# A change to a kernel

A Trainium2 kernel in raw Bass. Each change is traced through the code before it is run; then its result is given, and at the end why.

## The inputs

From the reference program:

~~~python
D_MODEL = 2048
BATCH = 1
SEQ = 512
DEPTH = 2
W_CONV = D_MODEL // 2
HEAD_DIM = 64
N_Q_HEADS = (D_MODEL // 2) // HEAD_DIM
N_KV_HEADS = N_Q_HEADS // 4
GQA_GROUP = N_Q_HEADS // N_KV_HEADS
W_ATT = N_Q_HEADS * HEAD_DIM
W_KV = N_KV_HEADS * HEAD_DIM
W_MIX = W_CONV + W_ATT
IN_SPLITS = [W_CONV, W_CONV, W_CONV, W_ATT, W_KV, W_KV, W_ATT]
W_IN = sum(IN_SPLITS)
CONV_WIDTH = 31
CONV_PAD = CONV_WIDTH // 2
WINDOW = 128
BLK = 128
NUM_BUCKETS = 32
MAX_DISTANCE = 128
PLE_DIM = 256
EPS = 1e-6
NEG = -1e30
DEPTH_2 = 1
N_MIXERS = 3
NORM_EPS = 1e-6
NEG_INF = -1e30
TINY = 1e-30
Q_BLOCK = 128
N_BUCKETS = 32
BUCKET_MAX_DIST = 2048
N_BIAS_HEADS = 16
LRU_WIDTH = D_MODEL
LRU_BLOCKS = 8
LRU_BLOCK_W = LRU_WIDTH // LRU_BLOCKS
CONV_W = 4
LRU_C = 8.0
DIL_PATTERNS = ((128, 1), (512, 4), (2048, 16))
N_DIL = len(DIL_PATTERNS)
DIL_HEADS = 16
DIL_HEAD_DIM = 64
DIL_WIDTH = DIL_HEADS * DIL_HEAD_DIM
DIL_IN_COLS = N_DIL * 3 * DIL_WIDTH + DIL_WIDTH
NSA_HEADS = 16
WIN = 512
def setup_inputs(seed=0):
    out = dict(first_inputs(seed))
    for name, value in second_inputs(seed + 1).items():
        if name != "x":
            out[name + "_2"] = value
    return out
def setup_inputs(seed=0):
    import zlib
    import numpy as np
    out = dict(_drawn_inputs(seed))
    spreads = {}
    factors = {'norm_g': 5.199,
     'conv_b': 3.633,
     'cln_g': 6.242,
     'cln_b': 6.936,
     'sink': 8.0,
     'pe_g': 15.867,
     'a_b_r_2': 40.429,
     'a_b_i_2': 8.0,
     'a_conv_b_2': 2.743}
    for name, (base, spread) in spreads.items():
        noise = np.random.default_rng([zlib.crc32(name.encode()), seed]).standard_normal(out[name].shape)
        drawn = base * np.exp(spread * noise) if base else spread * noise
        out[name] = jnp.asarray(drawn.astype(out[name].dtype))
    for name, factor in factors.items():
        out[name] = (out[name] * factor).astype(out[name].dtype)
    return out
~~~

## The kernel

This version passes the check below. Parts that the changes do not touch are left out, as marked.

~~~python
import concourse.bass as bass
from concourse import mybir
from contextlib import ExitStack, contextmanager
D = 2048
S = 512
P = 128
NT = D // P
DEPTH = 2
WC = D // 2
CT = WC // P
DH = 64
HQ, HKV, GQ = 16, 4, 4
TAPS = 31
MID = TAPS // 2
BLK = 128
NB = S // BLK
PK = 2
# ... lines 18 to 22 left out
UW = UT * P
RING = 4
WARM = 4
LOW_PARTS = 4
A_U, KV_U, Z_U, OUT_U, PE_U, PG_U = 48, 8, 32, 32, 4, 32
# ... lines 28 to 30 left out
OUT0 = Z0 + Z_U
PE0 = OUT0 + OUT_U
# ... lines 33 to 45 left out
PAIRS = HQ // 2 * NB
BLOCKS = (1, 2, 0, 3)
# ... lines 48 to 53 left out
W_FG, W_PRE, W_POST, W_CB, W_BR, W_BI, W_LAM, W_CW = (16 * i for i in range(8))
# ... lines 55 to 58 left out
class Steps:
    def __init__(self, eng, sem):
        self.eng, self.sem, self.base, self.n = eng, sem, 0, 0
    def did(self, ins):
        ins.then_inc(self.sem, 1)
        self.n += 1
    def settle(self, back=0):
        self.eng.wait_ge(self.sem, self.base + (self.n - back))
    @contextmanager
    def loop(self, lo, hi, per):
        base, n = self.base, self.n
        with self.eng.Fori(lo, hi) as i:
            self.base, self.n = base + (i * per + (n - lo * per) if per else n), 0
            yield i
            assert self.n == per, (self.n, per)
        self.base, self.n = base, n + per * (hi - lo)
# ... lines 75 to 80 stand in the diff
def build(nc, x, pin, lvec, vec2, relb, onehot, band, eye, w, out):
    F, R32 = mybir.dt.float32, mybir.dt.float32r
    ACT, ALU = mybir.ActivationFunctionType, mybir.AluOpType
    ctx = ExitStack()
    with ctx:
        def sb(name, cols, dt=F):
            return ctx.enter_context(nc.sbuf_tensor(name, [P, cols], dt))
        def sem(name):
            return ctx.enter_context(nc.semaphore(name))
        def tl(buf, t):
            return buf[:, bass.ds(t * S, S)]
        H = sb("H", NT * S)
        AR = 0
        PT = 2
        VT, KT, QT = 4, 6, 8
        XC = 8
        XH = sb("XH", NT * S, R32)
        XL = sb("XL", NT * S, R32)
        raw = sb("raw", RING * UW)
        WH = sb("WH", RING * UW, R32)
        WL = sb("WL", RING * UW, R32)
        Y = sb("Y", NT * S)
        a2 = sb("a2", 6 * S)
        T = sb("T", 6 * S)
        acc = sb("acc", S)
        rs = sb("rs", S)
        ident = sb("ident", P)
        ones = sb("ones", P, R32)
# ... lines 109 to 111 left out
        sm = sb("sm", 2 * 24)
        eps = sb("eps", 1)
        praw = a2[:, 0:PK * S]
        XCH0, XCL0, XCH1, XCL1 = (nc.alloc_sbuf_tensor_at(n, [P, 2 * S], R32, offset=nc.lookup_mloc(H).addr + (XC + 2 * i) * S * 4)
                                  for i, n in enumerate(("XCH0", "XCL0", "XCH1", "XCL1")))
        XCH, XCL = (XCH0, XCH1), (XCL0, XCL1)
        PH, PL = (nc.alloc_sbuf_tensor_at(n, [P, PK * S], R32, offset=nc.lookup_mloc(a2).addr + (1 + i) * PK * S * 4)
                  for i, n in enumerate(("PH", "PL")))
        SPLIT = nc.alloc_sbuf_tensor_at("SPLIT", [P, 2 * S], R32, offset=nc.lookup_mloc(T).addr + 4 * S * 4)
        banks = [ctx.enter_context(nc.psum_tensor(n, [P, S], F))
                 for n in ("acc0", "acc1", "att", "stat", "sc0", "sc1", "tr0", "tr1")]
        G, VB, N, SC, TR = banks[0:2], banks[2], banks[3], banks[4:6], banks[6:8]
        FOUR = banks[4:8]
# ... lines 125 to 128 left out
        def e_tile(t):
            return tl(T, 2 + t) if t < 4 else tl(a2, t - 4) if t < 6 else tl(Y, t - 6)
        NEAR = slice(BLK - 1, 3 * BLK)
        X_LEAD = 11
        def sum_part(k, low):
            if k >= 4 * DEPTH:
                return tl(PL if low else PH, k - 4 * DEPTH)
            return tl(SPLIT, low)
# ... lines 137 to 143 stand in the diff
                c = (10 + 3 * hh if b == 1 else 6 + 3 * hh) * BLK
                return (H if b == 1 else a2)[:, c:c + 3 * BLK]
            if b == 3 and hh:
# ... lines 147 to 165 stand in the diff
        wh_ready = sem("wh_ready")
        wl_ready = sem("wl_ready")
        w_used = sem("w_used")
        x_in = [sem(f"x_in{c}") for c in range(8)]
        lead_in = [sem(f"lead_in{s}") for s in range(2)]
        lead_high = sem("lead_high")
        lead_low = sem("lead_low")
# ... lines 173 to 187 left out
        y_ready = sem("y_ready")
        xh_ready = sem("xh_ready")
        xl_ready = sem("xl_ready")
# ... lines 191 to 210 left out
        v_ready = sem("v_ready")
        z_th = sem("z_th")
        scores_done = sem("scores_done")
        scores_taken = sem("scores_taken")
        exp_done = sem("exp_done")
        probs_ready = sem("probs_ready")
        tr_done = sem("tr_done")
# ... lines 218 to 223 stand in the diff
        e_out = sem("e_out")
        esq_ready = sem("esq_ready")
        esum_ready = sem("esum_ready")
        g_th = sem("g_th")
        fvar_ready = sem("fvar_ready")
        xc_ready = sem("xc_ready")
        xch_ready = sem("xch_ready")
# ... lines 231 to 247 left out
        def _(sp):
            def load(v, s):
                sp.dma_start(raw[:, s * UW:(s + 1) * UW],
                             w[bass.ds(v, 1)].rearrange("a p n -> (a p) n")).then_inc(raw_in[s], 16)
            def units(first, lo, hi, order=(0, 1, 2, 3)):
                with sp.Fori(0, (hi - lo) // RING) as i:
                    for s in range(RING):
                        sp.wait_ge(wl_ready, first + (i * RING + (lo + s + 1)))
                        load(first + (i * RING + (lo + order[s] + RING)), s)
            def pair_units(first, lo, hi):
                units(first, lo, hi, (0, 2, 1, 3))
            def gate_order(g):
                return (0, 1, 2, 3, 4) if g == 0 else (1, 0, 2, 3, 4)
            def h_dma(c, store, first=False):
                part = slice(c * 4 * S, (c + 1) * 4 * S)
                if store:
                    sp.dma_start(h_spill[:, part], H[:, part]).then_inc(h_out[c], 16)
                else:
                    sp.dma_start(H[:, part], x[:, part] if first else h_spill[:, part]).then_inc(h_in[c], 16)
            def load_bias(t):
                c = 3 * S
                sp.dma_start(a2[:, c:c + 6 * BLK].rearrange("p (g k) -> p g k", g=2),
                             bias_dram[2 * t:2 * t + 2].rearrange("g q k -> q g k")).then_inc(bias_in, 16)
            def load_x(c):
                part = slice(X_PARTS[c][0] * S, X_PARTS[c][1] * S)
                sp.dma_start(H[:, part], x[:, part]).then_inc(x_in[c], 16)
            def load_half(v, s, h, done):
                sp.dma_start(raw[:, s * UW + h * UW // 2:s * UW + (h + 1) * UW // 2],
# ... lines 276 to 290 left out
            sp.dma_start(T[0:32, 2 * S:2 * S + HQ], relb).then_inc(relb_in, 16)
            sp.dma_start(T[0:32, 0:S], onehot).then_inc(relb_in, 16)
            sp.dma_start(T[0:HQ, S:2 * S], band).then_inc(relb_in, 16)
            sp.dma_start(lv[:, :], lvec[0]).then_inc(lv_in, 16)
            sp.dma_start(ident[:, :], eye).then_inc(ident_in, 16)
            for s in range(RING):
                sp.wait_ge(wl_ready, s + 1)
                load(RING + s, s)
            for ly in range(DEPTH):
                u0 = ly * LAYER_U
                if ly:
                    sp.wait_ge(hsum_ready, ly * NT + NT)
                    sp.dma_start(lv[:, :], lvec[ly]).then_inc(lv_in, 16)
                units(u0, 4, 8)
                if ly == 0:
                    sp.wait_ge(line_ready, 1)
                    sp.dma_start(line_dram.ap(), T[0:HQ, 2 * S:3 * S]).then_inc(line_out, 16)
                    sp.wait_ge(line_out, 16)
                    sp.dma_start(bias_dram, bass.AP(line_dram, P - 1, [[S, HQ], [-1, P], [1, 3 * BLK]])).then_inc(line_out, 16)
                units(u0, 8, 12)
                sp.wait_ge(line_out, 32)
                load_bias(0)
                units(u0, 12, Z0 + NB)
                for t in range(1, CT):
                    sp.wait_ge(scores_taken, ly * (2 * PAIRS) + 2 * NB * t)
                    load_bias(t)
                    if t < CT - 1:
                        units(u0, Z0 + NB * t, Z0 + NB * (t + 1))
                pair_units(u0, OUT0 - RING, OUT0)
# ... lines 320 to 329 stand in the diff
                units(u0, PE0 - RING, PG0 + 12)
                for c in range(4):
                    sp.wait_ge(h_ready, ly * NT + 4 * (c + 1))
                    h_dma(c, True)
                    if c < 2:
                        units(u0, PG0 + 12 + 8 * c, PG0 + 20 + 8 * c)
                    elif c == 2:
                        pair_units(u0, LAYER_U - RING, LAYER_U)
                        units(u0, LAYER_U, LAYER_U + RING)
            units(B0, 4, RG0 - RING - B0)
            for c in range(2):
                sp.wait_ge(h_out[c], DEPTH * 16)
                h_dma(c, False)
            for n in range(GROUPS * GROUP_U):
                sp.wait_ge(wl_ready, RG0 - RING + n + 1)
                load(RG0 + n // GROUP_U * GROUP_U + gate_order(n // GROUP_U)[n % GROUP_U], n % RING)
            pair_units(B0, WO0 - RING - B0, WO0 - B0)
            units(B0, WO0 - B0, WO0 - B0 + 2 * RING)
            sp.wait_ge(y2_ready, NT)
            for c in range(2, 4):
                sp.wait_ge(h_out[c], DEPTH * 16)
                h_dma(c, False)
            sp.dma_start(praw, pin[DEPTH]).then_inc(p_in, 16)
            units(B0, WO0 - B0 + 2 * RING, WP0 - B0)
            pair_units(B0, WP0 - B0, WG0 - B0)
            units(B0, WG0 - B0, UNITS - B0 - RING)
            for lo, hi in ((0, 4), (4, 8), (8, 12), (12, 14), (14, 15)):
                sp.wait_ge(o_ready, hi)
                sp.dma_start(out[:, lo * S:hi * S], H[:, lo * S:hi * S]).then_inc(out_sent, 16)
            for h in range(2):
                sp.wait_ge(o_ready, NT + h)
                c = slice((NT - 1) * S + h * S // 2, (NT - 1) * S + (h + 1) * S // 2)
                sp.dma_start(out[:, c], H[:, c]).then_inc(out_sent, 16)
            sp.wait_ge(out_sent, 7 * 16)
        @block.gpsimd
        def _(pool):
            def lows(lo, hi):
                with pool.Fori(lo // RING, hi // RING) as i:
                    for s in range(RING):
                        pool.wait_ge(wh_ready, i * RING + (s + 1))
                        for k in range(LOW_PARTS):
                            c = slice(s * UW + k * UW // LOW_PARTS, s * UW + (k + 1) * UW // LOW_PARTS)
                            part = pool.tensor_tensor(WL[:, c], raw[:, c], WH[:, c].bitcast(F), ALU.subtract)
                        part.then_inc(wl_ready, 1)
            def low_part(s, k):
                c = slice(s * UW + k * UW // LOW_PARTS, s * UW + (k + 1) * UW // LOW_PARTS)
                return pool.tensor_tensor(WL[:, c], raw[:, c], WH[:, c].bitcast(F), ALU.subtract)
# ... lines 377 to 391 left out
        def _(act):
            def high(s):
                c = slice(s * UW, (s + 1) * UW)
                act.activation(WH[:, c], raw[:, c], ACT.Copy).then_inc(wh_ready, 1)
# ... lines 396 to 407 left out
            def xhigh(t, src, scale=1.0):
                act.activation(tl(XH, t), src, ACT.Copy, scale=scale).then_inc(xh_ready, 1)
            def root(dst, count, mean):
                act.wait_ge(stat_done, count)
                act.activation(dst, N[:, :], ACT.Sqrt, bias=eps[:, 0:1], scale=mean).then_inc(root_ready, 1)
            def split_high(k):
                act.activation(sum_part(k, 0), whole_sum(k), ACT.Copy).then_inc(sum_high, 1)
            def norm_col(n, t):
                return v2[:, bass.ds(n * NT + (W_NORM + t), 1)]
            act.dma_start(v2[:, :], vec2).then_inc(vec2_in, 16)
            act.wait_ge(tile_out, 1)
            act.activation(sm[:, 0:1], eps[:, 0:1], ACT.Copy)
            def half_high(s, h):
                c = slice(s * UW + h * UW // 2, s * UW + (h + 1) * UW // 2)
                act.wait_ge(raw_in[s] if h else lead_in[s], 16)
                act.activation(WH[:, c], raw[:, c], ACT.Copy).then_inc(wh_ready if h else lead_high, 1)
# ... lines 424 to 432 left out
            for t in range(NT):
                for c, (lo, hi) in enumerate(X_PARTS):
                    if t == lo:
                        act.wait_ge(x_in[c], 16)
                xhigh(t, tl(H, t), v2[:, W_NORM + t:W_NORM + t + 1])
# ... lines 438 to 446 left out
            for t in range(3, NT):
# ... lines 448 to 450 left out
                elif t in (12, 14):
                    prep(0, 2 + (t - 12) // 2)
            act.wait_ge(norm_ready, 1)
            for ly in range(DEPTH):
# ... lines 455 to 482 left out
                for t in range(CT):
# ... lines 484 to 486 left out
                    act.activation(tl(T, t % 2), tl(Y, t), ACT.Square).then_inc(ysq_ready, 1)
# ... lines 488 to 494 left out
                def values_out(j):
                    act.wait_ge(vtr_done, ly * 2 + (j + 1))
                    act.activation(H[:, VT * S:(VT + 2) * S].rearrange("p (t c) -> p t c", t=NB)[:, :, j * P:(j + 1) * P],
                                   TR[j][:, :].rearrange("p (t c) -> p t c", t=NB), ACT.Copy).then_inc(v_ready, 1)
                def exps(t):
                    st = sm[:, 24 * (t % 2):24 * (t % 2) + 24]
                    for c, b in enumerate(BLOCKS):
                        for hh in range(2):
                            k = 4 * hh + c
                            act.wait_ge(scores_taken, ly * (2 * PAIRS) + (2 * NB * t + 2 * c + hh + 1))
                            act.activation(pbuf(b, hh), pbuf(b, hh), ACT.Exp, scale=-1.0, bias=st[:, k:k + 1],
                                           accum_out=st[:, 8 + k:9 + k])
                    for hh in range(2):
# ... lines 508 to 528 stand in the diff
                        if u % 2 == 1:
                            j = u // 2
                            act.wait_ge(tile_out, n0 + (N_Z + j + 1 + 2))
                            act.activation(tl(T, 2 + j % 2), tl(T, j % 2), ACT.Tanh).then_inc(z_th, 1)
                        elif u // 2 < CT:
                            act.wait_ge(ln_ready, ly * CT + (u // 2 + 1))
                            act.activation(tl(T, 5), tl(Y, u // 2), ACT.Tanh).then_inc(ln_th, 1)
                        if u == Z_U - 2:
# ... lines 537 to 550 stand in the diff
                preps(u0, OUT0 + 16, PE0)
                for t in range(NT):
                    if t % 4 == 3:
                        prep(u0, PE0 + t // 4)
                    else:
                        act.wait_ge(e_done, ly * 12 + (t // 4 * 3 + t % 4 + 1))
                    act.activation(tl(Y, t), FOUR[t % 4][:, :], ACT.Copy, scale=0.5).then_inc(e_out, 1)
                    if t == 0:
                        act.wait_ge(tile_out, n0 + (N_PG + 2))
                    xhigh(t, tl(H, t))
                act.wait_ge(e_out, ly * NT + NT)
                for t in range(NT):
# ... lines 563 to 566 left out
                    act.activation(tl(T, 2 + t % 2), tl(Y, t), ACT.Square).then_inc(esq_ready, 1)
# ... lines 568 to 575 left out
                def square(t):
# ... lines 577 to 579 left out
                    if ly == DEPTH - 1:
                        if t:
                            act.wait_ge(fsum_ready, t)
                        act.activation(tl(T, 5), tl(H, t), ACT.Square,
                                       scale=v2[:, W_FG + t:W_FG + t + 1]).then_inc(fsq_ready, 1)
# ... lines 585 to 587 left out
                for t in range(2, NT):
                    prep(u0, PG0 + 2 * t)
                    square(t - 1)
                    if t == NT - 1:
                        for k in range(UT):
                            xhigh(k, tl(H, k), norm_col(ly + 1, k))
# ... lines 594 to 598 left out
                for k in range(UT, UT + 3):
                    xhigh(k, tl(H, k), norm_col(ly + 1, k))
                square(NT - 1)
                for k in range(UT + 3, NT - 1):
                    xhigh(k, tl(H, k), norm_col(ly + 1, k))
                xhigh(NT - 1, tl(H, NT - 1), norm_col(ly + 1, NT - 1))
            def xc_high(g):
                for m in range(2):
                    act.wait_ge(xc_ready, 2 * g + m + 1)
                    act.activation(tl(XCH[g % 2], m), tl(Y, 2 * g + m), ACT.Copy).then_inc(xch_ready, 1)
# ... lines 609 to 618 left out
            act.activation(rs[:, :], tl(T, 4), ACT.Sqrt, bias=eps[:, 0:1], scale=1.0 / D).then_inc(root_ready, 1)
            preps(B0, 4, 16)
            act.wait_ge(lam_ready, 1)
            act.activation(T[:, 4 * S:4 * S + NT], T[:, 4 * S:4 * S + NT], ACT.Exp, scale=-1.0).then_inc(lam_exp, 1)
# ... lines 623 to 627 left out
            for g in range(GROUPS):
# ... lines 629 to 637 left out
                for q, dst in ((0, la), (1, ti)):
                    for m in range(2):
# ... lines 640 to 642 left out
                        act.activation(dst(m), FOUR[2 * q + m][:, :], ACT.Tanh, scale=0.5,
# ... lines 644 to 650 left out
                for m in range(2):
                    act.activation(la(m), la(m), ACT.Tanh, scale=-1.0).then_inc(lru_exp, 1)
# ... lines 653 to 685 left out
            act.activation(PH[:, :], praw, ACT.Copy).then_inc(ph_ready, 1)
            osquares(4, 8)
            def e_evict(t):
# ... lines 689 to 696 left out
                act.activation(e_tile(t), E_BANKS[t % 4][:, :], ACT.Copy, scale=0.5).then_inc(e_out, 1)
            def h2_high(t):
                act.wait_ge(h2_ready, t + 1)
                if t % 2 == 0:
                    xhigh(t, TR[t // 2 % 2][:, :])
                    act.activation(tl(H, t), TR[t // 2 % 2][:, :], ACT.Copy).then_inc(h_copied, 1)
# ... lines 703 to 732 left out
        def _(dve):
# ... lines 734 to 739 left out
            def xlow(t, src, count, scale=1.0):
                dve.wait_ge(xh_ready, count)
                stt(tl(XL, t), src, scale, tl(XH, t).bitcast(F), ALU.mult, ALU.subtract).then_inc(xl_ready, 1)
            def split_low(k):
                dve.wait_ge(sum_high, k + 1)
                dve.tensor_tensor(sum_part(k, 1), whole_sum(k), sum_part(k, 0).bitcast(F), ALU.subtract).then_inc(sum_low, 1)
# ... lines 746 to 749 left out
            dve.memset(tl(Y, 0), 0.0).then_inc(warm, 1)
# ... lines 751 to 769 left out
            dve.memset(ones[:, :].bitcast(F), 1.0).then_inc(ones_ready, 1)
# ... lines 771 to 774 left out
            dve.tensor_tensor(VB[:, :], VB[:, :], rs[:, :], ALU.add).then_inc(hsum_ready, 1)
            dve.wait_ge(norm_ready, 1)
            for ly in range(DEPTH):
                u0 = ly * LAYER_U
                n0 = ly * LAYER_N
                x0 = ly * (3 * NT)
# ... lines 781 to 792 left out
                def channels(i, first):
                    for h in range(2):
# ... lines 795 to 800 left out
                        glu_bank = TR[1] if first and h == 1 else TRIO[0]
# ... lines 802 to 815 left out
                        for k, j in enumerate(side):
# ... lines 817 to 821 left out
                            if k == 18:
# ... lines 823 to 825 left out
                                stt(tl(H, t + QT), TRIO[2][:, :], -DH ** -0.5, rs[:, :],
# ... lines 827 to 830 left out
                        did(dve.tensor_tensor(VB[:, :], VB[:, :], y, ALU.add))
# ... lines 832 to 836 left out
                dve.memset(sm[:, 0:1], 0.0).then_inc(ysum_ready, 1)
                for j in range(2):
# ... lines 839 to 841 left out
                    dve.tensor_tensor(tl(H, KT + j), G[j][:, :], rs[:, :], ALU.mult).then_inc(tile_out, 1)
                dve.wait_ge(stat_done, ly * 4 + 2)
                did(dve.tensor_scalar(tl(T, 4), N[:, :], 1.0 / WC, None, ALU.mult))
                settle()
                for t in range(CT):
                    dve.tensor_tensor(tl(Y, t), tl(Y, t), tl(T, 4), ALU.subtract).then_inc(yc_ready, 1)
                def vsum(t):
                    part = (VB, SC[0])[t % 2]
# ... lines 850 to 856 left out
                    else:
# ... lines 858 to 860 left out
                        dve.tensor_tensor(VB[:, :], VB[:, :], acc[:, :], ALU.add).then_inc(vsum_ready, 1)
# ... lines 862 to 873 left out
                def ln(t):
                    settle()
                    did(stt(tl(Y, t), tl(Y, t), lv[:, V_LG + t:V_LG + t + 1], tl(T, 4), ALU.mult, ALU.mult))
                    settle()
                    dve.tensor_scalar(tl(Y, t), tl(Y, t), lv[:, V_LB + t:V_LB + t + 1], 0.5, ALU.add,
                                      ALU.mult).then_inc(ln_ready, 1)
                def swish(t):
                    dve.wait_ge(ln_th, ly * CT + (t + 1))
                    did(stt(tl(Y, t), tl(T, 5), 1.0, tl(Y, t), ALU.add, ALU.mult))
                def scores(t):
                    st = sm[:, 24 * (t % 2):24 * (t % 2) + 24]
                    dve.wait_ge(bias_in, ly * (16 * CT) + 16 * (t + 1))
                    for c, b in enumerate(BLOCKS):
                        n = keys_of(b)[1] * BLK
                        for hh in range(2):
                            k = 4 * hh + c
                            h = V_SINK + 2 * t + hh
                            off = 3 * S + hh * 3 * BLK + (BLK if b == 0 else 0)
                            dve.wait_ge(scores_done, ly * (2 * PAIRS) + (2 * NB * t + (2 * c + 2 if c < 2 else 2 * NB)))
                            dve.tensor_tensor_reduce(pbuf(b, hh), sbank(b, hh), a2[:, off:off + n], 1.0,
                                                     lv[:, h:h + 1], ALU.add, ALU.min, st[:, k:k + 1]).then_inc(scores_taken, 1)
                def finish(t):
                    st = sm[:, 24 * (t % 2):24 * (t % 2) + 24]
# ... lines 897 to 925 stand in the diff
                        if u % 2 == 0:
                            if u >= 2:
                                silu(j - 1)
                            if j < CT:
                                ln(j)
                        else:
# ... lines 932 to 935 left out
                        if u == Z_U - 2:
                            for t in range(CT):
                                xlow(t, tl(Y, t), x0 + (NT + t + 1))
                    if n % 3 == 0:
                        if n:
                            att_out(n // 3 - 1)
                        if n // 3 < CT:
# ... lines 943 to 951 stand in the diff
                        dve.wait_ge(h_in[c], ly * 16 + 16)
                    taken(i * 8 + (OUT0 + j // 2 * 4 + 3 + j % 2))
                    dve.tensor_tensor(tl(H, t), tl(H, t), OUT_BANKS[j][:, :], ALU.add).then_inc(tile_out, 1)
                with chain.loop(0, 2, 0) as i:
                    for j in range(4):
                        add_out(i, j)
                dve.wait_ge(ph_ready, ly + 1)
                dve.tensor_tensor(PL[:, :], praw, PH[:, :].bitcast(F), ALU.subtract).then_inc(pl_ready, 1)
# ... lines 960 to 963 left out
                for t in range(NT):
                    xlow(t, tl(H, t), x0 + (2 * NT + t + 1))
                for t in range(NT):
                    dve.wait_ge(esq_ready, ly * NT + (t + 1))
                    if t == 0:
                        dve.tensor_copy(VB[:, :], tl(T, 2)).then_inc(esum_ready, 1)
                    else:
                        dve.wait_ge(esum_ready, ly * NT + t)
                        dve.tensor_tensor(VB[:, :], VB[:, :], tl(T, 2 + t % 2), ALU.add).then_inc(esum_ready, 1)
                split_low(4 * ly + 3)
                ers, es, fs = N, TR[0], TR[1]
# ... lines 975 to 977 left out
                def scaled(t):
                    if t:
                        dve.wait_ge(h_ready, ly * NT + t)
                    did(stt(es[:, :], tl(Y, t), lv[:, V_PEG + t:V_PEG + t + 1], ers[:, :], ALU.mult, ALU.mult))
# ... lines 982 to 987 left out
                def sums(t):
                    dve.wait_ge(hsq_ready, ly * NT + (NT + t + 1))
                    if t == 0:
                        dve.tensor_copy(VB[:, :], tl(T, 2)).then_inc(hsum_ready, 1)
                    else:
                        dve.wait_ge(hsum_ready, ly * NT + (NT + t))
                        dve.tensor_tensor(VB[:, :], VB[:, :], tl(T, 2 + t % 2), ALU.add).then_inc(hsum_ready, 1)
# ... lines 995 to 1001 left out
                def next_low(t):
                    xlow(t, tl(H, t), x0 + (3 * NT + t + 1), col(v2, ly * NT + (W_NORM + NT + t)))
# ... lines 1004 to 1006 left out
                did(dve.reciprocal(ers[:, :], rs[:, :]))
# ... lines 1008 to 1041 left out
            did(dve.tensor_tensor(tl(T, 4), VB[:, :], rs1, ALU.mult))
# ... lines 1043 to 1151 left out
            def otile(t, j, bank, first=False, last=False, wait_all=True):
# ... lines 1153 to 1156 left out
                if first:
                    dve.tensor_copy(VB[:, :], tl(T, j)).then_inc(osum_ready, 1)
                else:
                    dst = acc if last else VB
                    dve.tensor_tensor(dst[:, :], VB[:, :], tl(T, j), ALU.add).then_inc(osum_ready, 1)
                dve.tensor_scalar(tl(Y, t), bank[:, :], col(v2, t + W_POST), None, ALU.mult).then_inc(tile_out, 1)
# ... lines 1163 to 1171 left out
            dve.tensor_tensor(PL[:, :], praw, PH[:, :].bitcast(F), ALU.subtract).then_inc(pl_ready, 1)
# ... lines 1173 to 1181 left out
            for t in range(NT):
# ... lines 1183 to 1187 left out
                if t >= 4 and t % 2 == 0:
                    dve.wait_ge(h_copied, t // 2 - 1)
                    dve.wait_ge(xl_ready, xb + 2 * NT + t - LAG)
                settle()
                dst = TR[t // 2 % 2][:, :] if t % 2 == 0 else tl(H, t)
                dve.tensor_tensor(dst, VB[:, :], tl(Y, t), ALU.add).then_inc(h2_ready, 1)
# ... lines 1194 to 1199 left out
            dve.wait_ge(xl_ready, xb + 3 * NT)
# ... lines 1201 to 1229 left out
        def _(pe):
# ... lines 1231 to 1235 left out
            def unit(u, s, half, bank, x_first=None):
                pe.wait_ge(wl_ready, u + 1)
                for k in range(UT):
                    kt = half * UT + k
                    if x_first is not None:
                        pe.wait_ge(xl_ready, x_first + (kt + 1))
                    last = three(bank[:, :], s, k, tl(XH, kt), tl(XL, kt), kt == 0, kt == NT - 1)
                last.then_inc(w_used, 1)
            def pair_unit(u, s, half, two, x_first):
                pe.wait_ge(wl_ready, u + 2)
                for k in range(UT):
# ... lines 1247 to 1255 left out
                    if x_first is not None:
                        pe.wait_ge(xl_ready, x_first + (kt + 1))
# ... lines 1258 to 1279 left out
            def whole_stat():
                pe.matmul(N[:, :], ones[:, :].bitcast(F), acc[:, :], start=True, stop=True).then_inc(stat_done, 1)
# ... lines 1282 to 1286 left out
            for _ in range(WARM):
                pe.matmul(TR[1][:, :], tl(Y, 0)[:, 0:P], tl(Y, 0), start=True, stop=True)
            def embed(first, n, sums, to=FOUR):
                for t in range(NT):
# ... lines 1291 to 1295 left out
                    elif sums is not None and t >= 2:
                        pe.wait_ge(tile_out, NB0 + 48 + t - 1)
                    for k in range(PK):
                        last = three(to[c][:, :], j, PK * c + k, tl(PH, k), tl(PL, k), k == 0, k == PK - 1)
                    last.then_inc(e_done if c < 3 else w_used, 1)
# ... lines 1301 to 1303 left out
            def lead_pair(half):
                for k in range(UT):
                    part, new = k * LOW_PARTS // UT, k * LOW_PARTS % UT == 0
                    kt = half * UT + k
                    first, final = kt == 0, kt == NT - 1
                    cols = [slice((2 * half + b) * UW + k * P, (2 * half + b) * UW + (k + 1) * P) for b in range(2)]
                    pe.wait_ge(xh_ready, kt + 1)
                    for b in range(2):
                        if k == 0 or (half == 0 and k == UT // 2):
                            if half == 0 and k == 0:
                                pe.wait_ge(lead_high, b + 1)
                            else:
                                pe.wait_ge(wh_ready, half * 2 + b + 1)
                        pe.matmul(G[b][:, :], WH[:, cols[b]], tl(XH, kt), start=first, stop=False)
                    for b in range(2):
                        if new and part < LOW_PARTS - 1:
                            pe.wait_ge(lead_low, half * 2 * (LOW_PARTS - 1) + 2 * part + b + 1)
                        elif new:
                            pe.wait_ge(wl_ready, half * 2 + b + 1)
                        pe.matmul(G[b][:, :], WL[:, cols[b]], tl(XH, kt), start=False, stop=False)
                    pe.wait_ge(xl_ready, kt + 1)
                    for b in range(2):
                        last = pe.matmul(G[b][:, :], WH[:, cols[b]], tl(XL, kt), start=False, stop=final)
                        if k == UT - 1:
                            last.then_inc(w_used, 1)
            for ly in range(DEPTH):
                u0 = ly * LAYER_U
                n0 = ly * LAYER_N
                x0 = ly * (3 * NT)
# ... lines 1333 to 1339 left out
                if ly:
                    pair_unit(u0, 0, 0, G, x0)
                    pair_unit(u0 + 2, 2, 1, G, x0)
# ... lines 1343 to 1347 left out
                if ly == 0:
# ... lines 1349 to 1352 left out
                    pe.matmul(TR[0][0:HQ, NEAR], T[0:32, 2 * S:2 * S + HQ], T[0:32, NEAR], start=True, stop=True).then_inc(line_mm, 1)
                    unit(6, 2, 0, TR[1])
                    unit(7, 3, 1, TR[1])
# ... lines 1356 to 1373 left out
                def turn_values():
                    pe.wait_ge(tile_out, n0 + (N_Z + 2))
                    for j in range(2):
                        for t in range(NB):
                            c = slice(t * P, (t + 1) * P)
                            last = pe.transpose(TR[j][:, c], tl(H, PT + j)[:, c], ident[:, :])
                        last.then_inc(vtr_done, 1)
                def scores(t):
# ... lines 1382 to 1411 stand in the diff
                        v, k = kt // UT, kt % UT
                        if kt % NT == 0:
                            pe.wait_ge(tile_out, n0 + (N_Z + kt // NT + 1))
                        if k == 0:
                            pe.wait_ge(wl_ready, u0 + (Z0 + v + 1))
                        last = three(G[kt // NT % 2][:, :], v % RING, k, tl(XH, kt % NT), tl(XL, kt % NT),
                                     kt % NT == 0, kt % NT == NT - 1)
                        if k == UT - 1:
                            last.then_inc(w_used, 1)
                        if kt == 2:
                            turn_values()
                    if n % 3 == 0:
                        if n:
# ... lines 1425 to 1432 stand in the diff
                        pair_unit(u0 + (i * 8 + (OUT0 + 4 * h)), 0, 0, OUT_BANKS[2 * h:2 * h + 2], x0 + NT if h == 0 else None)
                        pair_unit(u0 + (i * 8 + (OUT0 + 4 * h + 2)), 2, 1, OUT_BANKS[2 * h:2 * h + 2], x0 + NT if h == 0 else None)
                pe.wait_ge(tile_out, n0 + (N_OUT + 16))
                pe.wait_ge(pl_ready, ly + 1)
                embed(u0 + PE0, ly, None)
                pe.wait_ge(tile_out, n0 + (N_PG + 2))
                quad_tile(n0 + N_PG, u0 + PG0, 0, x0 + 2 * NT)
# ... lines 1440 to 1452 left out
            stat(4 * DEPTH + 1, VB)
# ... lines 1454 to 1456 left out
            for g in range(GROUPS):
                u = RG0 + GROUP_U * g
                n = NB0 + 16 + 2 * g
                def gates(j):
# ... lines 1461 to 1466 left out
                    for c in range(4):
                        for q in range(2):
                            last = three(FOUR[c][:, :], (u + j) % RING, 2 * c + q, tl(XCH[g % 2], q), tl(XCL[g % 2], q), q == 0, q == 1)
                    last.then_inc(w_used, 1)
# ... lines 1471 to 1501 left out
def units_of(a):
    k, n = a.shape
    return a.reshape(k // P, P, n // P, P).transpose(2, 1, 0, 3).reshape(n // P, P, 2, UW).transpose(0, 2, 1, 3).reshape(-1, P, UW)
def embed_units(a):
    return a.reshape(PK, P, 4, 4, P).transpose(2, 1, 3, 0, 4).reshape(4, P, UW)
def gate_units(r, i):
    import numpy as np
    both = np.stack([r, i], 1)
    return both.reshape(8, 2, 2, P, 2, P).transpose(0, 3, 1, 4, 2, 5).reshape(8, P, UW)
def heads(a, axis):
    import numpy as np
    shape = list(a.shape)
    b = np.moveaxis(a, axis, 0).reshape(2, 2, GQ, DH, -1).swapaxes(1, 2).reshape(shape[axis], -1)
    return np.moveaxis(b.reshape([shape[axis]] + shape[:axis] + shape[axis + 1:]), 0, axis)
def pairs(a):
    return a.reshape(*a.shape[:-1], 2, 2, GQ).swapaxes(-1, -2).reshape(a.shape)
def columns(a):
    return a.reshape(-1, P).T
def wide(a):
    return a.T.reshape(-1, P, a.shape[0]).transpose(1, 0, 2).reshape(P, -1)
def distance_tables():
    import numpy as np
    buckets, far = 32, 128
    rel = np.arange(-2 * BLK + 1, 2 * BLK)
    half = buckets // 2
    n = np.abs(rel)
    exact = half // 2
    large = exact + (np.log(np.maximum(n, 1) / exact) / np.log(far / exact) * (half - exact)).astype(np.int32)
# ... lines 1530 to 1584 left out
~~~

## The check

Each version is built for the chip and then run in the instruction-level simulator with its race detector on. The run must end, and the outputs must be finite and agree with the reference within bounds. A version can fail by a data race, a semaphore race, a deadlock, NaN or inf, wrong values, a read of memory that it has not written, or a refusal by the build. The simulator fills memory that was never written with NaN and refuses most reads of bytes that still belong to an earlier tile. The race detector takes semaphore waits and drains, with what follows from them, as order. Queue order serves between TensorE's matmuls and transposes, except in the row-tile case below; on another engine it does not order a compute instruction's write after an earlier compute instruction's read, whatever the distance. It also counts as data races, when nothing orders them, two engines on one PSUM bank and 32-partition quadrant, reads included; two matmuls from different row tiles of one tiling mode into one bank and quadrant; and two Pool instructions in which different Q7 cores both read or both write the same 16 partitions, the cores being counted from each operand's start partition. A wait on an engine's compute instruction covers its earlier compute instructions. Most reads of SBUF or PSUM bytes last written under another tensor's name are refused, padding included.

## Change 1, to the kernel above

~~~diff
--- before.py
+++ after.py
@@ -75,6 +75,17 @@
 def keys_of(b):
     lo = max(0, b - 1)
     return lo, min(NB, b + 2) - lo
+HB = BLK // 2
+def near_keys(b, half):
+    q = b * BLK + half * HB
+    return max(0, q - BLK), min(S, q + HB + BLK)
+QB = BLK // 4
+GROUPS_OF = S // QB
+def value_steps(i):
+    def seen(k):
+        near = [b for b in range(NB) if abs(4 * b + i - k) <= 4]
+        return k, near[0], near[-1] + 1
+    return [seen((i + s) % GROUPS_OF) for s in (12, 0, *range(1, 12), 13, 14, 15)]
 def queries_of(kb):
     lo, n = keys_of(kb)
     return (0, 2, 5, 8)[kb], lo, n
@@ -137,7 +148,9 @@
         def whole_sum(k):
             return (TR[1] if k == 4 * DEPTH + 1 else VB)[:, :]
         X_PARTS = ((0, 1), (1, 2), (2, 4), (4, 6), (6, 8), (8, 10), (10, 12), (12, 16))
-        TX = [H[:, 0:10 * BLK], nc.alloc_sbuf_tensor_at("TX1", [P, 10 * BLK], F, offset=nc.lookup_mloc(Y).addr + 15 * S * 4)[:, :]]
+        TXT = (H, nc.alloc_sbuf_tensor_at("TX1", [P, 10 * BLK], F, offset=nc.lookup_mloc(Y).addr + 15 * S * 4))
+        TXW = (NT * S, 10 * BLK)
+        TX = [TXT[0][:, 0:10 * BLK], TXT[1][:, :]]
         assert nc.lookup_mloc(a2).addr == nc.lookup_mloc(Y).addr + NT * S * 4
         def pbuf(b, hh):
             if b in (1, 2):
@@ -147,19 +160,29 @@
                 return acc[:, 0:2 * BLK]
             c = (18 + 2 * hh if b == 0 else 22) * BLK
             return a2[:, c:c + 2 * BLK]
-        def turned(kb, hh):
-            o, _, n = queries_of(kb)
-            return TX[hh][:, o * BLK:(o + n) * BLK]
-        def turned_of(b, hh):
-            lo, n = keys_of(b)
-            o = queries_of(lo)[0] + b - queries_of(lo)[1]
-            return TX[hh].rearrange("p (j q) -> p j q", q=BLK)[:, o:o + 2 * n - 1:2, :]
+        def turned(hh, k, b0, b1):
+            o, lo, n = queries_of(k // 4)
+            c = o * BLK + (k % 4 * n + b0 - lo) * QB
+            return TX[hh][:, c:c + (b1 - b0) * QB]
+        def turned_to(hh, b, kb, blocks):
+            o, lo, n = queries_of(kb)
+            nxt = queries_of(kb + 1) if blocks == 2 else (o, lo, n)
+            step = (nxt[0] - o) * BLK + (lo - nxt[1]) * QB
+            return bass.AP(TXT[hh], o * BLK + (b - lo) * QB, [[TXW[hh], P], [step, blocks], [n * QB, 4], [1, QB]])
+        def att_part(t, i):
+            return tl(H, QT + t).rearrange("p (b i q) -> p b i q", i=4, q=QB)[:, :, i, :]
+        def value_part(g, k):
+            if g == 0:
+                return Y, (CT * S + k * P)
+            return (Y, 12 * S + k * P) if k < 12 else (H, VT * S + (k - 12) * P)
         def sbank(b, hh):
             if b in (1, 2):
                 return (SC, (VB, N))[b - 1][hh][:, 0:3 * BLK]
             c = 0 if b == 0 else 2 * BLK
             return TR[hh][:, c:c + 2 * BLK]
         h_spill = nc.dram_tensor("h_spill", [P, NT * S], F).ap()
+        v_dram = nc.dram_tensor("v_spill", [P, 2 * S], F)
+        VALUE_BANKS = (VB, N, TR[0], TR[1])
         line_dram = nc.dram_tensor("bias_line", [HQ, S], F)
         bias_dram = nc.dram_tensor("bias_band", [HQ, P, 3 * BLK], F).ap()
         raw_in = [sem(f"raw_in{s}") for s in range(RING)]
@@ -218,6 +241,10 @@
         pt_ready = sem("pt_ready")
         pv_done = sem("pv_done")
         att_ready = sem("att_ready")
+        att_far = sem("att_far")
+        v_out = sem("v_out")
+        vr_in = [sem(f"vr_in{g}") for g in range(2)]
+        recip_ready = sem("recip_ready")
         ph_ready = sem("ph_ready")
         pl_ready = sem("pl_ready")
         e_done = sem("e_done")
@@ -320,10 +347,12 @@
                 pair_units(u0, OUT0, OUT0 + RING)
                 sp.wait_ge(y_ready, ly * NT + NT)
                 for c in range(4):
+                    if c == 2:
+                        pair_units(u0, OUT0 + RING, OUT0 + 8)
+                        sp.wait_ge(xl_ready, ly * (3 * NT) + 2 * NT)
                     if ly:
                         sp.wait_ge(h_out[c], ly * 16)
                     h_dma(c, False, ly == 0)
-                pair_units(u0, OUT0 + RING, OUT0 + 8)
                 sp.wait_ge(pv_done, ly * CT + CT)
                 sp.dma_start(praw, pin[bass.ds(ly, 1)].rearrange("a p n -> (a p) n")).then_inc(p_in, 16)
                 pair_units(u0, OUT0 + 8, PE0 - RING)
@@ -508,21 +537,35 @@
                         sink = act.activation(st[:, 16 + 4 * hh:20 + 4 * hh], st[:, 4 * hh:4 * hh + 4], ACT.Exp,
                                               bias=der[:, 2 * t + hh:2 * t + hh + 1])
                     sink.then_inc(exp_done, 1)
-                def probs_out(t):
-                    base = ly * (2 * PAIRS) + 2 * NB * t
-                    for hh in range(2):
-                        for b in (0, 3):
-                            act.wait_ge(tr_done, base + 2 * hh + 2)
-                            act.activation(turned_of(b, hh), sbank(b, hh).rearrange("p (k q) -> p k q", q=BLK),
-                                           ACT.Copy).then_inc(pt_ready, 1)
-                    for b in (1, 2):
+                def far_out(t):
+                    act.wait_ge(pv_done, ly * CT + (t + 1))
+                    for i in (2, 3):
+                        act.activation(att_part(t, i), VALUE_BANKS[i][:, 0:BLK].rearrange("p (b q) -> p b q", q=QB),
+                                       ACT.Copy).then_inc(att_far, 1)
+                def norms(t):
+                    act.wait_ge(recip_ready, ly * CT + (t + 1))
+                    st = sm[:, 24 * (t % 2):24 * (t % 2) + 24]
+                    for c, b in enumerate(BLOCKS):
                         for hh in range(2):
-                            act.wait_ge(tr_done, base + (2 * b + hh + 3))
-                            act.activation(turned_of(b, hh), sbank(b, hh).rearrange("p (k q) -> p k q", q=BLK),
-                                           ACT.Copy).then_inc(pt_ready, 1)
+                            k = 8 + 4 * hh + c
+                            act.activation(pbuf(b, hh), pbuf(b, hh), ACT.Copy, scale=st[:, k:k + 1]).then_inc(probs_ready, 1)
+                def value_copies():
+                    act.wait_ge(v_out, ly * 16 + 16)
+                    for g in range(2):
+                        for i in range(4):
+                            for kb0, kb1 in ((0, 4),) if g == 0 else ((0, 3), (3, 4)):
+                                buf, c = value_part(g, 4 * kb0)
+                                act.dma_start(buf[i * QB:(i + 1) * QB, c:c + (kb1 - kb0) * S].rearrange("p (k c) -> p k c", c=P),
+                                              bass.AP(v_dram, kb0 * BLK * 2 * P + g * P,
+                                                      [[2 * P, QB], [QB * 2 * P, 4 * (kb1 - kb0)], [1, P]])).then_inc(vr_in[g], 16)
                 values_out(0)
                 values_out(1)
+                act.wait_ge(v_ready, ly * 2 + 2)
+                act.dma_start(bass.AP(v_dram, 0, [[2 * P, P], [BLK * 2 * P, NB], [1, 2 * P]]),
+                              H[:, VT * S:(VT + 2) * S].rearrange("p (k c) -> p k c", k=NB)).then_inc(v_out, 16)
                 for n, ended in enumerate(UNITS_AT):
+                    if n % 3 == 2:
+                        norms(n // 3)
                     for u in ended:
                         if u < Z_U - 1:
                             prep(u0, Z0 + u)
@@ -537,14 +580,17 @@
                             act.wait_ge(y_ready, ly * NT + CT)
                             for t in range(CT):
                                 xhigh(t, tl(Y, t))
-                    if n % 3 == 0 and n // 3 < CT:
-                        exps(n // 3)
-                    elif n % 3 == 2:
-                        probs_out(n // 3)
+                    if n % 3 == 0:
+                        if n:
+                            far_out(n // 3 - 1)
+                        if n // 3 < CT:
+                            exps(n // 3)
+                    if n == 0:
+                        value_copies()
                 prep(u0, OUT0 - 1)
                 for t in range(CT, NT):
                     act.wait_ge(y_ready, ly * NT + (t + 1))
-                    xhigh(t, tl(Y, t))
+                    xhigh(t, tl(H, QT + t - CT))
                 preps(u0, OUT0, OUT0 + 16)
                 act.wait_ge(p_in, ly * 16 + 16)
                 act.activation(PH[:, :], praw, ACT.Copy).then_inc(ph_ready, 1)
@@ -897,29 +943,31 @@
                     dve.wait_ge(exp_done, ly * CT + (t + 1))
                     did(dve.tensor_tensor(st[:, 8:16], st[:, 8:16], st[:, 16:24], ALU.add))
                     settle()
-                    did(dve.reciprocal(st[:, 8:16], st[:, 8:16]))
-                    settle()
-                    for hh in range(2):
-                        for c in (2, 3):
-                            k = 8 + 4 * hh + c
-                            pb = pbuf(BLOCKS[c], hh)
-                            dve.tensor_scalar(pb, pb, st[:, k:k + 1], None, ALU.mult).then_inc(probs_ready, 1)
-                    for c in (0, 1):
+                    dve.reciprocal(st[:, 8:16], st[:, 8:16]).then_inc(recip_ready, 1)
+                def block_turns(t):
+                    base = ly * (2 * PAIRS) + 2 * NB * t
+                    if t:
+                        dve.wait_ge(pv_done, ly * CT + t)
+                    for c, b in enumerate(BLOCKS):
                         for hh in range(2):
-                            k = 8 + 4 * hh + c
-                            pb = pbuf(BLOCKS[c], hh)
-                            dve.tensor_scalar(pb, pb, st[:, k:k + 1], None, ALU.mult).then_inc(probs_ready, 1)
+                            dve.wait_ge(probs_ready, base + 2 * c + hh + 1)
+                            for kb, blocks in {0: ((0, 1), (1, 1)), 1: ((0, 1), (1, 2)), 2: ((1, 2), (3, 1)), 3: ((2, 1), (3, 1))}[b]:
+                                m = (kb - keys_of(b)[0]) * BLK
+                                last = dve.transpose(turned_to(hh, b, kb, blocks), pbuf(b, hh)[:, m:m + blocks * BLK])
+                            last.then_inc(pt_ready, 1)
                 def att_out(t):
                     dve.wait_ge(pv_done, ly * CT + (t + 1))
-                    dve.tensor_copy(tl(H, QT + t), TR[0][:, :]).then_inc(att_ready, 1)
+                    for i in (0, 1):
+                        dve.tensor_copy(att_part(t, i), VALUE_BANKS[i][:, 0:BLK].rearrange("p (b q) -> p b q", q=QB)).then_inc(att_ready, 1)
                 def silu(j):
                     dve.wait_ge(z_th, ly * NT + (j + 1))
                     did(stt(tl(T, j % 2), tl(T, 2 + j % 2), 1.0, tl(T, j % 2), ALU.add, ALU.mult))
                     if j >= CT:
-                        dve.wait_ge(att_ready, ly * CT + (j - CT + 1))
+                        dve.wait_ge(att_ready, 2 * (ly * CT + (j - CT + 1)))
+                        dve.wait_ge(att_far, 2 * (ly * CT + (j - CT + 1)))
                     settle()
-                    dve.tensor_tensor(tl(Y, j), tl(Y, j) if j < CT else tl(H, QT + j - CT), tl(T, j % 2),
-                                      ALU.mult).then_inc(y_ready, 1)
+                    y = tl(Y, j) if j < CT else tl(H, QT + j - CT)
+                    dve.tensor_tensor(y, y, tl(T, j % 2), ALU.mult).then_inc(y_ready, 1)
                 for n, ended in enumerate(UNITS_AT):
                     for u in ended:
                         j = u // 2
@@ -943,9 +991,11 @@
                             scores(n // 3)
                     elif n % 3 == 1:
                         finish(n // 3)
+                    else:
+                        block_turns(n // 3)
                 silu(NT - 1)
                 for t in range(CT, NT):
-                    xlow(t, tl(Y, t), x0 + (NT + t + 1))
+                    xlow(t, tl(H, QT + t - CT), x0 + (NT + t + 1))
                 def add_out(i, j):
                     t = i * 4 + j
                     for c in range(4):
@@ -1382,30 +1432,30 @@
                     for b in BLOCKS:
                         if b == 0 and t == 0:
                             pe.wait_ge(v_ready, ly * 2 + 2)
+                        elif b == 2:
+                            pe.wait_ge(att_ready, 2 * (ly * CT + t))
                         elif b == 0:
-                            pe.wait_ge(att_ready, ly * CT + t)
-                        lo, nk = keys_of(b)
+                            pe.wait_ge(att_far, 2 * (ly * CT + t))
                         for hh in range(2):
                             r = slice(hh * DH, (hh + 1) * DH)
-                            pe.matmul(sbank(b, hh), tl(H, QT + t)[r, b * BLK:(b + 1) * BLK],
-                                      tl(H, KT + t // GQ)[r, lo * BLK:(lo + nk) * BLK],
-                                      start=True, stop=True).then_inc(scores_done, 1)
-                def turn(t):
-                    base = ly * (2 * PAIRS) + 2 * NB * t
-                    for k, (b, hh) in enumerate(((0, 0), (3, 0), (0, 1), (3, 1), (1, 0), (1, 1), (2, 0), (2, 1))):
-                        pe.wait_ge(probs_ready, base + k + 1)
-                        for m in range(keys_of(b)[1]):
-                            c = slice(m * BLK, (m + 1) * BLK)
-                            last = pe.transpose(sbank(b, hh)[:, c], pbuf(b, hh)[:, c], ident[:, :])
-                        last.then_inc(tr_done, 1)
+                            for c in range(2):
+                                k0, k1 = near_keys(b, c)
+                                q0, o = b * BLK + c * HB, keys_of(b)[0] * BLK
+                                last = pe.matmul(sbank(b, hh)[c * HB:(c + 1) * HB, k0 - o:k1 - o], tl(H, QT + t)[r, q0:q0 + HB],
+                                                 tl(H, KT + t // GQ)[r, k0:k1], start=True, stop=True)
+                            last.then_inc(scores_done, 1)
                 def values(t):
                     pe.wait_ge(pt_ready, ly * (2 * PAIRS) + 2 * NB * (t + 1))
-                    for kb, b0, b1 in ((1, 0, 3), (2, 3, 4), (2, 1, 3), (0, 0, 2), (3, 2, 4)):
-                        lo = queries_of(kb)[1]
-                        for hh in range(2):
-                            v0 = VT * S + kb * 2 * P + (2 * (t // GQ) + hh) * DH
-                            last = pe.matmul(TR[0][hh * DH:(hh + 1) * DH, b0 * BLK:b1 * BLK], H[:, v0:v0 + DH],
-                                             turned(kb, hh)[:, (b0 - lo) * BLK:(b1 - lo) * BLK], start=kb == 1, stop=kb == 3)
+                    if t % GQ == 0:
+                        pe.wait_ge(vr_in[t // GQ], 64 * (1 + t // GQ) * (ly + 1))
+                    for n, each in enumerate(zip(*(value_steps(i) for i in range(4)))):
+                        for i, (k, b0, b1) in enumerate(each):
+                            rows = slice(i * QB, (i + 1) * QB)
+                            buf, c = value_part(t // GQ, k)
+                            for hh in range(2):
+                                last = pe.matmul(VALUE_BANKS[i][hh * DH:(hh + 1) * DH, b0 * QB:b1 * QB],
+                                                 buf[rows, c + hh * DH:c + (hh + 1) * DH], turned(hh, k, b0, b1)[rows, :],
+                                                 start=n == 0, stop=n == GROUPS_OF - 1)
                     last.then_inc(pv_done, 1)
                 for n in range(Z_STEPS):
                     for kt in range(Z_CUTS[n], Z_CUTS[n + 1]):
@@ -1425,8 +1475,6 @@
                             values(n // 3 - 1)
                         if n // 3 < CT:
                             scores(n // 3)
-                    elif n % 3 == 2:
-                        turn(n // 3)
                 with pe.Fori(0, NT // 4) as i:
                     for h in range(2):
                         pe.wait_ge(tile_out, n0 + (i * 4 + (N_OUT + 2 * h)))
~~~

### Trace

1. The diff, in order.
 - Helpers: `near_keys` (key span of a 64-query half), `value_steps` (16 key groups of 32 keys per query group i).
 - TX1 is kept as a tensor. `turned` and `turned_to` index TX by key group. `att_part`, `value_part`, DRAM `v_spill` and `VALUE_BANKS = (VB, N, TR[0], TR[1])` are new.
 - Semaphores `att_far`, `v_out`, `vr_in[2]`, `recip_ready`.
 - SP: H tiles 8-15 reload after `xl_ready` 2*NT, with OUT loads moved ahead.
 - ACT: `probs_out` replaced by `norms`, `far_out`, a value spill and `value_copies`; `xhigh` of attention from H.
 - DVE: `finish` ends at the reciprocal; `block_turns` transposes; `att_out` copies two banks; `silu` works in place in H.
 - PE: scores by halves, `turn` removed, values in 32-row tiles.

2. Does the DVE transpose give the layout that `turned` reads? It turns 32x32 blocks, so row group i keeps queries 4b+i, and its rows become keys within a 32-key group. `turned_to` writes key group c at `n * QB * c`, offset `(b - lo) * QB`. `turned` reads `o * BLK + (k % 4 * n + b0 - lo) * QB`: the same place.

3. Two-block form, b=1, kb=1: start 2*128+32=288. kb=2 starts at 5*128+0=640. The difference is 352, and `step` = 3*128-32 = 352. For b=2: 320 and 672, again 352. n is 3 on both. The one-block form has step 0 with count 1. Sources for b=1 are `m`=0 (one block) and 128 (two), for b=2 0 (two) and 256 (one), all inside the 3-block pbuf. All 10 blocks of each TX are filled. The output is 4-D against a 2-D input with equal counts. The Trainium skill gives the DVE transpose as SBUF to SBUF in 32x32 blocks with both dims ÷32, but does not say what the builder asks of a 4-D output against a 2-D input.

4. Do `value_steps` cover everything? s=12 gives k=12+i, blocks 2..3 for every i. s=0 gives k=i, blocks 0..1. So the first two steps touch all four 32-column pieces. `start=n == 0` clears bits in the bank for quadrants 2hh and 2hh+1 only; step two finds clear bits and overwrites; all later steps add. A wrap, i=3 and s=13, gives k=0, |4b+3|<=4, block 0. Skipped pairs differ by 5 groups or more, distance at least 129, outside the 128 window. Block ranges stay inside `queries_of(k//4)`: k=3, b=2, i=0 differs by 5 and is skipped.

5. Row tiles: row group i writes only `VALUE_BANKS[i]`, so different row tiles of the value matmuls never meet in one bank. Scores use rows of hh into banks chosen by hh; blocks 0 and 3 share TR[hh] with the same row tile. Halves c use partitions 0-63 and 64-127. Start partitions 0/32/64/96 for the 32-row value operands, and 0/64 for the 64-row score operands and outputs, are legal.

6. Unwritten score columns: b=1, half 0 writes columns 0..319, while DVE reads 0..383. Columns 320..383 for queries 128..191 lie at distance 129 or more and carry the mask bias, so finite old contents vanish beside it. Are they ever unwritten? TR banks were filled by `turn_values`. SC[0] and VB take `vsum`, and N takes the stat, full width; b=2 leaves its gaps in VB and N. `SC[1]`'s earlier writer is in lines left out; `FOUR` and `TRIO` tiles are full width. b=0 leaves 192..255 and b=3 leaves the first 64, both beyond distance 128.

7. Spill: source [p, kb, 256], DRAM row (kb*128+p)*256, 131072 elements, equal to P*2*S. It waits `v_ready` ly*2+2. Copies wait `v_out` ly*16+16, then read 32 rows at pitch 256 and groups at 8192. g=0: 4 DMAs, 64. g=1: 8 DMAs, 128. PE waits `64 * (1 + g) * (ly + 1)`, the full totals. Destinations are Y tiles 8..11, Y 12..14 and H tile 4. TX1 starts at Y tile 15, so nothing overlaps. H tile 4's old data was read by the spill, closed by `v_out`. Attention output no longer goes to Y 8..15, so Y values survive.

8. Layer 1 reuse of Y 8..14: layer 0's embed tiles there were read by DVE and ACT before `h_ready`. ACT has since waited for DVE and PE through `vtr_done`, which follows `tile_out`.

9. ACT `norms(t)` reads reciprocals after `recip_ready`; DVE waited `exp_done`, which also orders ACT's own exp writes before the in-place scaling. Counts: `probs_ready` in BLOCKS order is 2c+hh+1, as `block_turns` waits. `pt_ready` gives 8 per t, and PE waits 8(t+1).

10. Write after read on DVE: scores(t+1) rewrites pbuf that the transposes read. Between them `att_out(t)` waits `pv_done`, and PE waited `pt_ready`. TX reuse is closed by `pv_done` in `block_turns`. The sm half: scores(t+2) follows DVE's wait for all `probs_ready` of t; ACT exps(t+2) follows `scores_taken`.

11. PSUM turnover: values(t-1) writes the banks after `pt_ready`, past every DVE score read. scores(t), b=2, waits `att_ready` 2*(ly*CT+t), b=0 waits `att_far` at the same number, and b=1 uses SC, which values never touch. ACT reads TR while DVE reads VB and N: different banks.

12. Does moving the ACT work deadlock? At n=3t+1 DVE signals recip; at 3t+2 ACT scales, then DVE transposes after its ended units; at 3t+3 PE runs values, DVE and ACT evacuate, and PE continues scores. n=24 runs `far_out(7)` and `att_out(7)` before `silu(15)`. No cycle appears.

13. SP: after H tiles 0..7, `pair_units(OUT0 + RING, OUT0 + 8)` needs `wl_ready` up to OUT0+8. Units OUT0+4..7 were loaded earlier, and their slots free when PE finishes the h=0 pairs, which need only XH/XL. `add_out` waits all four `h_in`, but PE's first two pairs do not. So SP proceeds, meets `xl_ready` 2*NT and loads tiles 8..15. That wait also protects in-place attention in H, since each xlow waited for xhigh.

14. Can the first OUT pair overwrite a bank that `far_out(7)` or `att_out(7)` still reads? Its kt=0 waits only for `wl_ready`, early xh and xl tiles and `tile_out` N_OUT. `OUT_BANKS` is left out, so its first pair cannot be named. The second pair waits N_OUT+2 and comes behind the first pair's `xl_ready` waits for all 16 tiles, so after silu(15), hence after `att_far`.

15. Weighing: no certain fault appears. The residual risks are the shape of the transpose at build and the unseen OUT_BANKS. The riskiest new access is values into VB, N and TR beside the next scores, closed by `pe.wait_ge(att_far, 2 * (ly * CT + t))` and its `att_ready` partner. The forecast is a pass.

Verdict before the run: it passes the check (chance of passing: 75 in 100).

### Result

The version passed the check. It also gave the right result on a Trainium2 chip.

## Why change 1 passed

A near version failed with a semaphore race:

~~~text
SemaphoreRace: PE (I-10952) waits for semaphore $175 vr_in >= 64, which can be met by Activation (I-1700) (incremented it to 16), Activation (I-1701) (incremented it to 32), Activation (I-1702) (incremented it to 48), Activation (I-1703) (incremented it to 64) and also by Activation (I-1708) (incremented it to 144), Activation (I-1709) (incremented it to 160), Activation (I-1710) (incremented it to 176), Activation (I-1711) (incremented it to 192): on hardware the wait may pass after either.
~~~

From that version to this one:

~~~diff
--- before.py
+++ after.py
@@ -244,5 +244,5 @@
         att_far = sem("att_far")
         v_out = sem("v_out")
-        vr_in = sem("vr_in")
+        vr_in = [sem(f"vr_in{g}") for g in range(2)]
         recip_ready = sem("recip_ready")
         ph_ready = sem("ph_ready")
@@ -558,5 +558,5 @@
                                 act.dma_start(buf[i * QB:(i + 1) * QB, c:c + (kb1 - kb0) * S].rearrange("p (k c) -> p k c", c=P),
                                               bass.AP(v_dram, kb0 * BLK * 2 * P + g * P,
-                                                      [[2 * P, QB], [QB * 2 * P, 4 * (kb1 - kb0)], [1, P]])).then_inc(vr_in, 16)
+                                                      [[2 * P, QB], [QB * 2 * P, 4 * (kb1 - kb0)], [1, P]])).then_inc(vr_in[g], 16)
                 values_out(0)
                 values_out(1)
@@ -1448,5 +1448,5 @@
                     pe.wait_ge(pt_ready, ly * (2 * PAIRS) + 2 * NB * (t + 1))
                     if t % GQ == 0:
-                        pe.wait_ge(vr_in, 16 * (ly * 12 + (4 if t == 0 else 12)))
+                        pe.wait_ge(vr_in[t // GQ], 64 * (1 + t // GQ) * (ly + 1))
                     for n, each in enumerate(zip(*(value_steps(i) for i in range(4)))):
                         for i, (k, b0, b1) in enumerate(each):
~~~

The easiest place to break is the relay of value copies from ACT's DMA queue to PE. `value_copies` issues twelve DMAs in a row with no wait between them: four for g=0 and eight for g=1. The Trainium skill's DMA page says completion is not in issue order, and that increments from a later DMA in flight can fill the count of an earlier one on a shared semaphore.

The near version kept one `vr_in` and waited for `4` increments at t=0, that is 64. Its message says that this wait can be met by I-1700 to I-1703 (16 to 64) and also by I-1708 to I-1711 (144 to 192). The latter are likely the g=1 copies of i=2 and 3. PE could then read g=0 values that had not landed.

Here `.then_inc(vr_in[g], 16)` gives each group its own count, and `pe.wait_ge(vr_in[t // GQ], 64 * (1 + t // GQ) * (ly + 1))` asks for everything issued on it so far: 64 then 128 for g=0, and 128 then 256 for g=1. No proper subset reaches these totals. Layer 1's copies come only after PE has consumed layer 0's. The rule comes from that page, and the message confirms it. Wrong values from the near version on a chip: not run.

The trace in hindsight. The forecast was right. Step 7 decided it: it counted 64 for g=0 and 128 for g=1 and matched them to "the full totals". It did not say that a partial count on one shared semaphore is the danger, and step 15 ranked the `att_far` wait as the riskiest place instead. Step 8 rests partly on left-out lines, as do step 6 on `SC[1]`, step 12 on `UNITS_AT` and `Z_STEPS`, and step 14 on `OUT_BANKS`. The pass settles, for the check, the transpose shape left open in step 3, the old contents in step 6 and the first OUT pair in step 14. The separate chip run gave the right result.

To carry over. When several DMAs are issued without waits between them and a consumer needs only some of them, give that group its own semaphore and wait for the full total issued on it, since a partial count on a shared one can be filled by the others.
